# A change to a kernel

A Trainium2 kernel in raw Bass. Each change is traced through the code before it is run; then its result is given, and at the end why.

## The inputs

From the reference program:

~~~python
D_MODEL = 2048
BATCH = 1
SEQ = 256
DEPTH = 2
NORM_EPS = 1e-6
BLOCK = 128
LRU_WIDTH = 1024
LRU_BLOCKS = 8
LRU_BLOCK_DIM = LRU_WIDTH // LRU_BLOCKS
CONV_WIDTH = 4
LRU_C = 8.0
SWA_Q_HEADS = 16
SWA_KV_HEADS = 2
SWA_HEAD_DIM = 64
SWA_GROUP = SWA_Q_HEADS // SWA_KV_HEADS
SWA_WIDTH = SWA_Q_HEADS * SWA_HEAD_DIM
SWA_KV_WIDTH = SWA_KV_HEADS * SWA_HEAD_DIM
WINDOW = 128
EVEN_SPLITS = [LRU_WIDTH, LRU_WIDTH, SWA_WIDTH, SWA_KV_WIDTH, SWA_KV_WIDTH, SWA_WIDTH]
EVEN_IN = sum(EVEN_SPLITS)
EVEN_MIX = LRU_WIDTH + SWA_WIDTH
MLA_HEADS = 8
MLA_Q_RANK = 768
MLA_KV_RANK = 512
MLA_NOPE = 128
MLA_ROPE = 64
MLA_V = 128
MLA_WIDTH = MLA_HEADS * MLA_V
ROPE_THETA = 10000.0
DIFF_HEADS = 8
DIFF_QK = 64
DIFF_V = 2 * DIFF_QK
DIFF_QK_WIDTH = DIFF_HEADS * 2 * DIFF_QK
DIFF_WIDTH = DIFF_HEADS * DIFF_V
DIFF_LAYER_IDX = 1
DIFF_LAMBDA_INIT = 0.8 - 0.6 * math.exp(-0.3 * DIFF_LAYER_IDX)
ODD_IN = sum(ODD_SPLITS)
ODD_MIX = MLA_WIDTH + DIFF_WIDTH
GRID_W = 64
CTX_LEN = 256
def setup_inputs(seed=0):
    out = dict(first_inputs(seed))
    for name, value in second_inputs(seed + 1).items():
        if name != "x":
            out[name + "_2"] = value
    return out
def setup_inputs(seed=0):
    import zlib
    import numpy as np
    out = dict(_drawn_inputs(seed))
    spreads = {}
    factors = {'l0_gate_x_b': 8.0,
     'l0_gate_a_b': 8.0,
     'l0_sinks': 6.919,
     'l1_q_norm': 8.0,
     'l1_kv_norm': 8.0,
     'l1_lambda_q2': 4.414,
     'l1_lambda_k2': 3.03,
     'l1_subln': 4.736,
     'norm_w_2': 4.799,
     'final_norm_w_2': 2.816}
    for name, (base, spread) in spreads.items():
        noise = np.random.default_rng([zlib.crc32(name.encode()), seed]).standard_normal(out[name].shape)
        drawn = base * np.exp(spread * noise) if base else spread * noise
        out[name] = __import__('jax').numpy.asarray(drawn.astype(out[name].dtype))
    for name, factor in factors.items():
        out[name] = (out[name] * factor).astype(out[name].dtype)
    return out
~~~

## The kernel

This version passes the check below. Parts that the changes do not touch are left out, as marked.

~~~python
from contextlib import ExitStack
import numpy as np
import concourse.bass as bass
from concourse import mybir
F32 = mybir.dt.float32
F32R = mybir.dt.float32r
ALU = mybir.AluOpType
ACT = mybir.ActivationFunctionType
AX = mybir.AxisListType.X
ds = bass.ds
P = 128
T = 256
TT = T // P
# ... lines 14 to 17 left out
RING = 4
SLOT = 1152
LRU_W = 1024
SWA_Q, SWA_KV, SWA_D = 1024, 128, 64
# ... lines 22 to 25 left out
CQ_T, CKV_T = Q_RANK // P, KV_RANK // P
# ... lines 27 to 33 left out
STAGES = [("lru", 4, 8), ("kv", 1, 8), ("swa", 4, 8), ("out0", 4, 8),
          ("cq", 3, 8), ("diff", 4, 16), ("mla", 4, 8), ("out1", 4, 8),
          ("ret", 8, 16), ("four", 8, 8), ("out2", 4, 16), ("conv", 16, 16), ("out3", 4, 16)]
DMAS = {"lru": 2, "kv": 5, "swa": 2, "out0": 1, "cq": 1, "diff": 1, "mla": 1, "out1": 1,
        "ret": 2, "four": 2, "out2": 1, "conv": 1, "out3": 1}
COUNT = {s: n for s, n, _ in STAGES}
# ... lines 40 to 46 stand in the diff
for _s, _n, _p in STAGES:
    PIECE0[_s], BANK0[_s], FULL0[_s], LAND0[_s] = _g, _b, _f, _l
    _g, _b, _f = _g + _n * _p, _b + _n * len(BANKS[_s]), _f + _n * FULLS[_s]
    _l += _n * _p // RING * 16 * DMAS[_s]
# ... lines 51 to 57 stand in the diff
    ADA_AT[_at] = ADA_AT.get(_at, ()) + (_n,)
_first = [(s, i) for s in ("swa", "out0", "cq", "diff", "mla", "out1") for i in range(COUNT[s])]
for _n in range(8):
    _s, _i, _p = _where[ADA_K * (_n + 1) - 1]
    ADA_SUM[_first[_first.index((_s, _i)) + 1]] = _n
# ... lines 63 to 69 stand in the diff
    (0, 0), (0, 16), (0, 32), (0, 64), (0, 96), (0, 104), (0, 112), (0, 120))
ADA_B, G_Q, G_KV, G_SUB, C_X = (1, 0), (1, 96), (1, 102), (1, 106), (1, 107)
# ... lines 72 to 78 left out
    before = np.where(j > i, 0.0, NEG).astype(f)
# ... lines 80 to 96 left out
    first = np.concatenate([ident, band, full, np.concatenate([cos64, cos64], 0),
                            np.concatenate([sin64, sin64], 0), rot], 1)
# ... lines 99 to 116 left out
    return np.ascontiguousarray(first, dtype=f), np.ascontiguousarray(second, dtype=f)
def build(nc, d, out, stop_after=None):
    ctx = ExitStack()
    with ctx:
# ... lines 121 to 148 left out
        lru_c = sb("lru_c", [P, 4, 8])
# ... lines 150 to 157 left out
        k_raw = sb("k_rope_raw", [P, T])
# ... lines 159 to 168 left out
        acc_x2 = sb("acc_x2", [P, ADA_N])
# ... lines 170 to 190 left out
        zc = yt[:, 16:26, :]
# ... lines 192 to 197 left out
        PS = ctx.enter_context(nc.psum_tensor("banks", [P, 8, 512], F32))
        def bank(n):
# ... lines 200 to 205 stand in the diff
        s_par = [sem("first_params_landed"), sem("other_params_landed")]
        s_ident = sem("identity_landed")
# ... lines 208 to 214 left out
        s_free = sem("proj_banks_free")
        s_aw = [sem(f"ada_landed{k}") for k in range(ADA_RING)]
        s_au = sem("ada_piece_used")
        s_aps = sem("ada_cols_in_psum")
        s_acol = sem("ada_cols_read")
# ... lines 220 to 242 left out
        S = {}
        for stage, names in {
            "lru": ("conv", "gates", "gate", "tanh", "sig", "y"),
            "swa": ("gate", "scores", "max", "exp", "prob", "probT", "probT_sb", "o", "y"),
            "cq": ("squares", "sums", "mean", "root", "gained", "hi", "lo"),
            "diff": ("gate", "scores", "max", "exp", "prob", "probT", "probT_sb", "o", "sq", "sum", "mean", "root", "y"),
            "mla": ("gate", "rot", "rope", "scores", "max", "exp", "prob", "probT", "probT_sb", "o", "y"),
# ... lines 250 to 282 left out
        def ada_steps(stage, first, i, p):
# ... lines 284 to 287 left out
            if stage == "four" and 1 <= first < 5:
                return [(ADA_K * (i - 1 + ADA_FOUR) + q, q) for q in EIGHTHS.get(p, ())]
# ... lines 290 to 292 left out
        def ada_ring_of(stage):
            return {"ret": ada_ring2, "four": ada_ring3, "conv": ada_ring3}.get(stage, ada_ring)
# ... lines 295 to 307 stand in the diff
        FOURS = [(4 * q, 4) for q in range(4)]
        GROUPS = {"out0": FOURS, "out1": [FOURS[0], FOURS[2], FOURS[3], FOURS[1]]}
        GROUPS["out2"] = GROUPS["out3"] = [(2 * q, 2) for q in range(8)] + [(KT + f, n) for f, n in FOURS]
        MIX0 = {"out0": 0, "out1": 4, "out2": 8, "out3": 20}
        def out_cols(i):
            return i * -512 + (D - 512)
        NORM_OF = {"lru": 0, "cq": 1, "ret": 4, "conv": 5}
        def out_pair(stage, p):
            return (0, 1, 4, 5, 6, 7, 2, 3)[p] if stage == "out1" else p
# ... lines 317 to 422 left out
        lru_x = view(scr_a[:, 0:518], 2, 259)
        lru_xc, lru_g, lru_gi, lru_gr, lru_r, lru_u, lru_sg = (
            scr_a[:, 518 + 512 * n:1030 + 512 * n] for n in range(7))
        gate_w = scr_a[:, 4102:4614].rearrange("p (b w n) -> p b w n", b=2, w=2)
        swa_q, swa_g = scr_a[:, 0:512], scr_a[:, 512:1024]
# ... lines 428 to 440 left out
        four_u, four_g = scr_b[:, 0:512], scr_b[:, 512:1024]
# ... lines 442 to 445 left out
        gate_rows = scr_b[:, 2560:4608]
        gate_diag = view(scr_b[:, 0:2048], 16, P)
        out_t = view(scr_b[:, 0:1024], TT, 512)
        def pcol(which, n, width=1):
# ... lines 450 to 477 left out
        def bank_count(stage, i, n):
            return BANK0[stage] + len(BANKS[stage]) * i + n
# ... lines 480 to 497 left out
        def _(pool):
# ... lines 499 to 512 left out
            with pool.Fori(1, COUNT["lru"]) as i:
                pool.wait_ge(S["lru"]["gates"], i)
                gates(i)
            if wanted("ret"):
                pool.wait_ge(s_yl, MIX0["out1"] + len(GROUPS["out1"]))
                pool.dma_start(ctx_sb, d["ctx_2"].rearrange("o (t p) n -> p (o t) n", p=P)).then_inc(s_ctx, 16)
                pool.dma_start(gain_bc, d["final_norm_gain"].partition_broadcast(P)).then_inc(s_gain, 16)
                pool.wait_ge(s_acol, ADA_RET)
# ... lines 521 to 529 left out
            if wanted("out3"):
                pool.wait_ge(s_yl, MIX0["out3"] + len(GROUPS["out3"]))
                pool.dma_start(gain_bc, d["final_norm_w_2"].partition_broadcast(P)).then_inc(s_gain, 16)
        @block.scalar
        def _(sc):
            def split(stage):
                def run(i, hook, first=0):
                    for p in range(PIECES[stage]):
                        g = pieces_before(stage, i) + p
                        landed(sc, stage, i, p)
                        if not isinstance(g, int) or g >= RING:
                            sc.wait_ge(s_used, g - (RING - 1))
                        for dst, src in layouts(stage, i, p):
                            last = nc.scalar.activation(dst(w_hi[:, p % RING, :]), src(w_raw[:, p % RING, :]), ACT.Copy)
                        last.then_inc(s_hi, 1)
                        hook(p)
                return run
            def copy(dst, src, **k):
                return nc.scalar.activation(dst, src, ACT.Copy, **k)
# ... lines 549 to 575 left out
            def out_sums(stage):
                def added(i):
# ... lines 578 to 580 left out
                    else:
                        sc.wait_ge(s_added, (0 if stage == "out2" else COUNT["out2"]) + i + 1)
# ... lines 583 to 590 left out
            def mix(stage, q):
                kt, n = GROUPS[stage][q]
                dst, at = mix_dst(stage, kt)
                copy(dst[:, at:at + n, 0:T], yt[:, kt:kt + n, :]).then_inc(s_yh, 1)
            def mix_pair(i):
                copy(act2[:, ds(2 * i, 2), 0:T], yt[:, ds(2 * i, 2), :]).then_inc(s_yh, 1)
            def lru(p, i):
                s = S["lru"]
# ... lines 599 to 611 stand in the diff
                                             bias=pcol(GA_B, 2 * i + b))
# ... lines 613 to 625 stand in the diff
                if p == 2:
                    full(sc, "kv", 0, 2)
                    for h in range(4):
                        last = copy(kT4[:, h, :], halves(bank(A))[:, h // 2, :])
                    last.then_inc(s_free, 1)
                    for h in range(4):
                        last = copy(v4[:, h, :, :], bank(B)[:, 0:256].rearrange("p (t g n) -> p t g n", t=2, g=2)
                                    [:, :, h // 2, :])
                    last.then_inc(s_free, 1)
            def exps(s_tile, heads, done, sink=False):
# ... lines 636 to 640 left out
                for h in heads:
                    for b, (lo, hi) in enumerate(((0, 128), (128, 384))):
                        last = nc.scalar.activation(v[:, h, lo:hi], v[:, h, lo:hi], ACT.Exp,
# ... lines 644 to 646 left out
            def swa(p, i):
                s = S["swa"]
                if p == 2:
                    sc.wait_ge(s["y"], i + 1)
# ... lines 651 to 659 stand in the diff
                    for n in range(2):
                        sc.wait_ge(s["max"], 2 * i + n + 1)
                        exps(swa_s, (2 * n, 2 * n + 1), s["exp"], True)
                if p == 6:
                    sc.wait_ge(s["probT"], i + 1)
                    copy(view(swa_t, 4, 384), PS[:, 4:8, 0:384]).then_inc(s["probT_sb"], 1)
# ... lines 666 to 678 stand in the diff
            def cq_end(p, i=2):
                s = S["cq"]
                if p == 2:
                    cq_evac(2, True)
                    nc.scalar.drain()
                    nc.scalar.activation(cq_sq, zc, ACT.Square).then_inc(s["squares"], 1)
# ... lines 685 to 687 left out
                if p == 8:
                    sc.wait_ge(s["gained"], 1)
                    copy(cn[:, :, 0:T], zc).then_inc(s["hi"], 1)
            def diff(p, i):
                s = S["diff"]
                if p == 2:
                    if isinstance(i, int) and i == 0:
                        sc.wait_ge(S["cq"]["lo"], 1)
                    sc.wait_ge(s["y"], i + 1)
                    full(sc, "diff", i, 1)
                    copy(at_q, bank(A), scale=64 ** -0.5).then_inc(s_free, 1)
                    full(sc, "diff", i, 2)
                    copy(at_k, bank(B)).then_inc(s_free, 1)
# ... lines 701 to 721 left out
            def mla(p, i):
                s = S["mla"]
                if p == 2:
# ... lines 725 to 727 left out
                    copy(mla_qr0, PS[:, 4, 0:T], scale=MLA_SCALE).then_inc(s_free, 1)
                    copy(at_q, bank(A), scale=MLA_SCALE).then_inc(s_free, 1)
                    copy(at_k, bank(B)).then_inc(s_free, 1)
# ... lines 731 to 739 left out
            def ret(p, i):
                s = S["ret"]
                if p == 2:
                    sc.wait_ge(s["y"], i + 1)
                    full(sc, "ret", i, 1)
                    copy(ret_qk, bank(A)).then_inc(s_free, 1)
                    for t in range(TT):
                        full(sc, "ret", i, 2 + t)
                        copy(ret_vg[:, t, :], bank((C, B)[t])).then_inc(s_free, 1)
# ... lines 749 to 775 left out
                if p == 14:
                    sc.wait_ge(s["tokT"], i + 1)
                    copy(yt[:, ds(2 * i, 2), :], halves(bank(6))).then_inc(s["y"], 1)
            def four(p, i):
                s = S["four"]
# ... lines 781 to 789 stand in the diff
                    sc.wait_ge(s["cols"], i + 1)
                    copy(four_c, PS[:, 4:6, 0:T]).then_inc(s["cols_sb"], 1)
                if p == 6:
                    sc.wait_ge(s["rows"], i + 1)
                    copy(four_f, halves(bank(6))).then_inc(s["rows_sb"], 1)
# ... lines 795 to 803 left out
            def gate_rows_copy(n):
                sc.wait_ge(s_gb, n)
                copy(view(gate_rows, 4, 512), PS[:, 4:8, :]).then_inc(s_gr, 1)
# ... lines 807 to 826 left out
            def parameters():
# ... lines 828 to 833 left out
                nc.scalar.activation(nlam[:, :], nlam[:, :], ACT.Exp).then_inc(s_pe_, 1)
# ... lines 835 to 858 left out
            def decay_to_end():
                sc.wait_ge(s_dec, 1)
                nc.scalar.activation(state_w[:, :, :], state_w[:, :, :], ACT.Exp).then_inc(s_stw, 1)
# ... lines 862 to 873 left out
            split("lru")(0, placed({**first_steps, 7: [parameters]}))
            def second_lru(p):
                placed({5: [decay_ready]})(p)
# ... lines 877 to 883 stand in the diff
                def swa_and_mix(p, i):
                    swa(p, i)
                    if i == 1 and p in (0, 5):
                        sc.wait_ge(S["lru"]["y"], COUNT["lru"] + 1)
                        mix("out0", p // 5)
                stage_loop(sc, "swa", split("swa"), swa_and_mix, kv)
            if wanted("out0"):
                n = COUNT["swa"] - 1
                post0, sums0 = out_sums("out0")
                stage_loop(sc, "out0", split("out0"), post0, placed({
                    2: [step(swa, 2, n), projections_through("out0"), *mixes("out0", 2), step(swa, 4, n)],
                    5: [step(swa, 6, n)],
# ... lines 896 to 903 stand in the diff
                def mla_and_mix(p, i):
                    mla(p, i)
                    if i == COUNT["mla"] - 2 and p in (6, 7):
                        sc.wait_ge(s_used, pieces_before("mla", i + 1) + 4)
                        mix("out1", p - 6)
                stage_loop(sc, "mla", split("mla"), mla_and_mix, squeezed(diff, COUNT["diff"] - 1))
            if wanted("out1"):
                n = COUNT["mla"] - 1
                post1, sums1 = out_sums("out1")
                stage_loop(sc, "out1", split("out1"), post1, placed({
# ... lines 914 to 947 left out
            if wanted("out3"):
# ... lines 949 to 959 left out
                for h in range(2):
                    half = slice(h * D // 2, (h + 1) * D // 2)
                    copy(x[:, 0, half], gained[:, 0, half], scale=stat[:, 3, 0:1]).then_inc(s_first, 1)
        @block.vector
        def _(ve):
            drain = nc.vector.drain
            tt = nc.vector.tensor_tensor
            stt = nc.vector.scalar_tensor_tensor
            ts = nc.vector.tensor_scalar
            def ada_column(group):
# ... lines 970 to 974 left out
                r.then_inc(s_acol, 1)
# ... lines 976 to 991 left out
            def split(stage):
                def run(i, hook, first=0):
                    for p in range(PIECES[stage]):
                        g = pieces_before(stage, i) + p
                        ve.wait_ge(s_hi, g + 1)
                        for dst, src in layouts(stage, i, p):
                            last = tt(dst(w_lo[:, p % RING, :]), src(w_raw[:, p % RING, :]),
                                      dst(w_hi[:, p % RING, :]).bitcast(F32), ALU.subtract)
                        last.then_inc(s_lo, 1)
                        hook(p)
                        group = ada_group(stage, first, i)
                        if group and p == group[6]:
                            ada_column(group)
                        for a, k in ada_steps(stage, first, i, p):
                            ada_step(stage, a, k)
                return run
            def root(k):
# ... lines 1009 to 1012 left out
                ts(stat[:, 1, :], stat[:, 0, :], 1.0 / D, EPS, ALU.mult, ALU.add).then_inc(s_n["mean"], 1)
# ... lines 1014 to 1079 left out
            def mix(stage, q):
                kt, n = GROUPS[stage][q]
                dst, at = mix_dst(stage, kt)
# ... lines 1083 to 1089 left out
            def lru(p, i):
                s = S["lru"]
                if p == 2:
                    ve.wait_ge(s_free, bank_count("lru", i, 1))
                    xc = halves(lru_xc)
                    for b in range(2):
                        ts(xc[:, b, :], lru_x[:, b, 3:259], pcol(CONV_W, 24 + 2 * i + b),
                           pcol(CONV_B, 2 * i + b), ALU.mult, ALU.add)
                    for tap in range(3):
                        drain()
                        for b in range(2):
                            last = stt(xc[:, b, :], lru_x[:, b, tap:tap + T], pcol(CONV_W, 8 * tap + 2 * i + b),
                                       xc[:, b, :], ALU.mult, ALU.add)
                    last.then_inc(s["conv"], 1)
# ... lines 1104 to 1125 stand in the diff
            def kv(p, i=0):
                pass
            def scores_max(s_tile, heads, mask, first_bank, done, sink=None):
                h0, n = heads[0], len(heads)
                v = s_tile.rearrange("p (h c) -> p h c", c=384)[:, h0:h0 + n, :]
                tt(v, PS[:, first_bank + h0:first_bank + h0 + n, 0:384],
                   mask.unsqueeze(1).broadcast_to([P, n, 384]), ALU.add)
# ... lines 1133 to 1142 left out
                ts(soft[:, 1, both], soft[:, 0, both], -1.0, None, ALU.mult).then_inc(done, 1)
# ... lines 1144 to 1155 left out
            def swa(p, i):
# ... lines 1157 to 1169 left out
                if p == 7:
                    ve.wait_ge(s["o"], i + 1)
                    ve.wait_ge(s["gate"], i + 1)
                    tt(yt[:, ds(2 * i + 8, 2), :], halves(bank(4)), halves(swa_g), ALU.mult).then_inc(s["y"], 1)
            def cq_end(p, i=2):
                s = S["cq"]
                if p == 6:
                    ve.wait_ge(s["sums"], 1)
                    ts(cq_r[:, 0, :], PS[:, 5, 0:T], 1.0 / Q_RANK, EPS, ALU.mult, ALU.add)
                    ts(cq_r[:, 1, :], PS[:, 7, 0:T], 1.0 / KV_RANK, EPS, ALU.mult, ALU.add).then_inc(s["mean"], 1)
# ... lines 1180 to 1193 left out
                if p == 9:
                    ve.wait_ge(s["hi"], 1)
                    tt(cn[:, :, T:2 * T], zc, cn[:, :, 0:T].bitcast(F32), ALU.subtract).then_inc(s["lo"], 1)
            def diff(p, i):
# ... lines 1198 to 1201 left out
                if p == 9:
# ... lines 1203 to 1209 left out
                    tt(v[:, :, 0, :], v[:, :, 0, :], v[:, :, 1, :], ALU.add).then_inc(s["prob"], 1)
                if p == 14:
                    ve.wait_ge(s["sum"], i + 1)
                    ts(dif_r, bank(5), 1.0 / 128, EPS, ALU.mult, ALU.add).then_inc(s["mean"], 1)
                if p == 15:
# ... lines 1215 to 1220 left out
                    tt(yt[:, ds(2 * i + 8, 2), :], halves(dif_o), halves(at_g), ALU.mult).then_inc(s["y"], 1)
            def mla(p, i):
                s = S["mla"]
                if p == 2:
# ... lines 1225 to 1228 left out
                    tt(mla_qr, mla_qr, mla_qr0, ALU.add).then_inc(s["rope"], 1)
# ... lines 1230 to 1235 left out
                if p == 7:
                    ve.wait_ge(s["o"], i + 1)
                    ve.wait_ge(s["gate"], i + 1)
                    tt(yt[:, ds(2 * i, 2), :], halves(bank(5)), halves(at_g), ALU.mult).then_inc(s["y"], 1)
            def ret(p, i):
                s = S["ret"]
                if p == 0:
                    ts(ret_D, rel_up, lg[:, ds(i, 1)], None, ALU.mult)
                    drain()
                    stt(ret_D, rel_dn, lg[:, ds(i + RET_H, 1)], ret_D, ALU.mult, ALU.add).then_inc(s["arg"], 1)
                if p == 4:
# ... lines 1247 to 1250 left out
                    tt(ret_qk, ret_qk, ret_tmp, ALU.add).then_inc(s["rope"], 1)
                if p == 5:
# ... lines 1253 to 1255 left out
                    tt(halves(ret_xi), halves(ret_xi), q2, ALU.mult).then_inc(s["scaled"], 1)
                if p == 8:
                    ve.wait_ge(s["scores"], i + 1)
                    stt(ret_tmp, bank(7), K_SCALE, ret_D, ALU.mult, ALU.mult).then_inc(s["decayed"], 1)
                if p == 9:
                    ve.wait_ge(s["sq"], i + 1)
                    ts(ret_stat[:, 1, :], ret_stat[:, 0, :], 1.0 / T, EPS, ALU.mult, ALU.add).then_inc(s["mean"], 1)
# ... lines 1263 to 1271 left out
            def four(p, i):
                s = S["four"]
                if p == 0:
                    ve.wait_ge(S["ret"]["y"], COUNT["ret"] + 1)
                    ve.wait_ge(s_free, bank_count("four", i, 1))
# ... lines 1277 to 1279 left out
                if p == 7:
                    ve.wait_ge(s["o"], i + 1)
                    ve.wait_ge(s["gate"], i + 1)
                    tt(yt[:, ds(2 * i + 16, 2), :], halves(bank(7)), halves(four_g), ALU.mult).then_inc(s["y"], 1)
            def conv(p, i):
                s = S["conv"]
                if p == 2:
                    ve.wait_ge(s_free, bank_count("conv", i, 2))
# ... lines 1288 to 1293 left out
                if p == 8:
# ... lines 1295 to 1297 left out
                    for tap, src, dst in ((1, (0, 64), (0, 64)), (0, (0, 63), (1, 64)), (2, (1, 64), (0, 63))):
                        for b in range(2):
                            w = pcol(CONV3_W, 32 * tap + 2 * i + b)
                            zs, vs = z[:, b, :, src[0]:src[1]], v[:, b, :, dst[0]:dst[1]]
                            if tap == 1:
                                ts(vs, zs, w, None, ALU.mult)
                            else:
                                stt(vs, zs, w, vs, ALU.mult, ALU.add)
                        drain()
                    tt(yt[:, ds(2 * i, 2), :], halves(bank(4)), halves(conv_y), ALU.mult).then_inc(s["y"], 1)
            def out_of(stage):
                def add(p, i):
                    if p != 2:
                        return
                    if stage in ("out0", "out1"):
# ... lines 1313 to 1324 stand in the diff
                    tt(xs, xs, out_t, ALU.add).then_inc(s_added, 1)
                    if stage == "out3":
                        drain()
                        ve.wait_ge(s_gain, 32)
                        tt(gained[:, :, ds(out_cols(i), 512)], xs,
                           gain_bc[:, ds(out_cols(i), 512)].unsqueeze(1).broadcast_to([P, TT, 512]), ALU.mult)
                return add
# ... lines 1332 to 1341 left out
                ve.sem_inc(S["conv"][name], 1)
# ... lines 1343 to 1363 left out
            def parameters():
# ... lines 1365 to 1367 left out
                e, z, z2, acc = (lru_c[:, k, :] for k in (1, 2, 3, 0))
# ... lines 1369 to 1377 left out
                ts(acc, z2, 1.0 / 17, None, ALU.mult)
                for k in range(15, 1, -2):
                    drain()
                    stt(acc, acc, 1.0 / k, z2, ALU.add, ALU.mult)
                drain()
                stt(acc, acc, 1.0, z, ALU.add, ALU.mult)
                ts(e, pc[:, 0, LAM[1]:LAM[1] + 8], -1.0, 0.0, ALU.mult, ALU.max)
                drain()
                ts(acc, acc, 2.0, None, ALU.mult)
# ... lines 1387 to 1392 stand in the diff
                drain()
            norm0 = (0, lambda f: pcol(G_L0, f), None, act)
# ... lines 1395 to 1397 left out
            def second_norm():
                add0(2, COUNT["out0"] - 1)
# ... lines 1400 to 1426 left out
            def decay_weights():
                ve.wait_ge(s_stw, 1)
                ts(state_w[:, :, :], state_w[:, :, :], K_SCALE, None, ALU.mult).then_inc(s_stw, 1)
# ... lines 1430 to 1441 left out
            split("lru")(0, placed({**steps, 5: [*steps[5], lambda_sums], 6: [*steps[6], clear_history]}))
            def second_lru(p):
# ... lines 1444 to 1450 stand in the diff
                def swa_and_mix(p, i):
                    swa(p, i)
                    if i == 1 and p in (1, 6):
                        mix("out0", p // 6)
                stage_loop(ve, "swa", split("swa"), swa_and_mix, kv)
            if wanted("out0"):
                n = COUNT["swa"] - 1
                add0 = out_of("out0")
                stage_loop(ve, "out0", split("out0"), add0, placed({
# ... lines 1460 to 1462 left out
                split("cq")(0, placed(norm_steps(second_norm, *norm1)))
# ... lines 1464 to 1506 left out
                split("conv")(0, placed(norm_steps(last_block, *norm5)))
# ... lines 1508 to 1510 left out
            if wanted("out3"):
# ... lines 1512 to 1522 left out
                for h in range(2):
                    half = slice(h * D // 2, (h + 1) * D // 2)
                    ts(x[:, 1, half], gained[:, 1, half], stat[:, 3, 1:2], None, ALU.mult).then_inc(s_second, 1)
        @block.tensor
        def _(te):
            mm = nc.tensor.matmul
            def features(out, slot, c, a, kt, start, stop):
                hi, lo = w_hi[:, slot, c:c + P], w_lo[:, slot, c:c + P]
                mm(out, hi, a[:, kt, 0:T], start=start, stop=False, skip_group_check=True)
                mm(out, hi, a[:, kt, T:2 * T], start=False, stop=False, skip_group_check=True)
                return mm(out, lo, a[:, kt, 0:T], start=False, stop=stop, skip_group_check=True)
            def tokens(out, slot, c, n, a, kt, t, start, stop):
                return tokens_of(out, w_hi[:, slot, c:c + n], w_lo[:, slot, c:c + n], a, kt, t, start, stop)
            def tokens_of(out, hi, lo, a, kt, t, start, stop):
                ah, al = a[:, kt, t * P:(t + 1) * P], a[:, kt, T + t * P:T + (t + 1) * P]
                mm(out, ah, hi, start=start, stop=False, skip_group_check=True)
                mm(out, ah, lo, start=False, stop=False, skip_group_check=True)
# ... lines 1540 to 1549 stand in the diff
                    te.wait_ge(s_n["tile"], NORM_BANKS[NORM_OF[stage]] + BANKS[stage][n - 1] + 1)
            def half(b, n):
                return PS[:, b, n * T:(n + 1) * T]
            def project(stage, i, p):
                slot = p % RING
# ... lines 1555 to 1557 left out
                if stage in ("lru", "swa", "cq", "four"):
                    partial = stage == "cq" and isinstance(i, int) and i == 2
                    n = 384 if partial else 512
# ... lines 1561 to 1567 stand in the diff
                        if last and q == 1:
                            filled(r)
                    return r
                if stage == "kv":
                    if first:
                        enter(stage, i, 2)
                    for t in range(2):
# ... lines 1575 to 1579 left out
                        for k in range(TT):
                            r = tokens(PS[:, B, k * P:(k + 1) * P], slot, t * 384 + 256, P, act, 2 * p + t, k,
                                       st and k == 0, sp_)
                    return r
                if stage in GROUPS:
                    for k in range(TT):
                        if first:
# ... lines 1587 to 1593 stand in the diff
                    return r
                if stage == "diff":
                    for b, c in ((A, 0), (B, 256), (C, 768)):
                        if first:
                            enter(stage, i, 1 + b)
                        for q in range(2):
                            r = features(half(b, q), slot, c + q * P, act, p, first and q == 0, last)
# ... lines 1601 to 1607 left out
                if stage == "mla":
# ... lines 1609 to 1616 left out
                    if p < 6:
                        if p == 4:
                            enter(stage, i, 5)
                        for t in range(2):
                            kt = CQ_T + 2 * (p - 4) + t
# ... lines 1622 to 1629 left out
                    for t in range(3):
                        kt = 3 * (p - 6) + t
# ... lines 1632 to 1668 left out
            def ada_sums(group):
                n, _, bank, x_sum, c_sum, _, _ = group
                te.wait_ge(s_au, ADA_K * (n + 1))
                for c, acc in enumerate((x_sum, c_sum) if c_sum is not None else (x_sum,)):
                    for b in range(4):
                        at = 500 + 4 * c + b
# ... lines 1675 to 1689 left out
            def norm(k, src, first, others):
                diag = norm_scratch(k)[1]
                def pair(b):
                    if k == 4:
                        te.wait_ge(s_n["tile"], NORM_BANKS[3] + b + 1)
                    for f in (2 * b, 2 * b + 1):
                        for t in range(TT):
                            c = (f % 2) * T + t * P
                            dst, tokens = PS[:, b, c:c + P], src[:, t, f * P:(f + 1) * P]
# ... lines 1699 to 1736 left out
            def lru(p, i):
# ... lines 1738 to 1747 left out
            def kv(p, i=0):
# ... lines 1749 to 1766 left out
            def swa(p, i):
                s = S["swa"]
                if p == 0:
                    te.wait_ge(s_free, bank_count("swa", i, 1))
# ... lines 1771 to 1799 left out
            def diff(p, i):
                s = S["diff"]
                q, k = halves(at_q), halves(at_k)
                if p == 1:
                    te.wait_ge(s_free, all_left("diff", i))
# ... lines 1805 to 1822 left out
            def mla(p, i):
# ... lines 1824 to 1826 left out
                if p == 0:
                    te.wait_ge(s_free, bank_count("mla", i, 2))
# ... lines 1829 to 1831 left out
                if p == 1:
                    te.wait_ge(s_free, bank_count("mla", i, 4))
# ... lines 1834 to 1854 left out
            def ret(p, i):
# ... lines 1856 to 1866 left out
                if p == 5:
                    te.wait_ge(s["rope"], i + 1)
                    te.wait_ge(s_acol, i + ADA_RET + 1)
# ... lines 1870 to 1873 left out
                if p == 7:
# ... lines 1875 to 1878 left out
                    for t in range(TT):
                        at = slice(t * P, (t + 1) * P)
# ... lines 1881 to 1885 left out
                if p == 12:
                    te.wait_ge(s["tok"], i + 1)
                    for e in range(2):
                        for t in range(TT):
                            r = nc.tensor.transpose(PS[:, 6, e * T + t * P:e * T + (t + 1) * P],
                                                    halves(ret_tok)[:, t, e * P:(e + 1) * P], ident[:, :])
                    r.then_inc(s["tokT"], 1)
            def four(p, i):
                s = S["four"]
                if p == 1:
                    te.wait_ge(s["folded"], i + 1)
                    te.wait_ge(s["y"], i + 1)
                    u = halves(four_u)
                    for n, (part, first) in enumerate(((four_e, 0), (four_o, T))):
# ... lines 1900 to 1906 left out
                if p == 3:
# ... lines 1908 to 1910 left out
                            r = mm(half(6, e), four_c[:, n, e * P:(e + 1) * P], dft_fold[:, n, :], start=n == 0,
                                   stop=n == 1, skip_group_check=True)
# ... lines 1913 to 1918 stand in the diff
                            r = mm(half(7, e), fno[:, c, e * P:(e + 1) * P], four_f[:, c, :], start=c == 0,
# ... lines 1920 to 1933 left out
            def gates_rows(n):
                te.wait_ge(s_acol, ADA_CONV if n == 1 else ADA_END)
# ... lines 1936 to 1963 left out
            if wanted("cq"):
                def first_columns():
                    te.wait_ge(s_free, all_left("out0", 2))
                    te.wait_ge(s_acol, 2)
                norm(1, x, first_columns, lambda: te.wait_ge(s_free, BANK0["cq"]))
                run("cq")(0, nothing, 0)
                run("cq")(1, nothing, 1)
                run("cq")(2, nothing, 2)
            if wanted("diff"):
                stage_loop(te, "diff", run("diff"), diff, cq_end)
# ... lines 1974 to 1980 stand in the diff
            if wanted("ret"):
                def context():
                    te.wait_ge(s_ctx, 16)
                    te.wait_ge(s_acol, ADA_RET)
                def tokens_scaled():
                    te.wait_ge(s_fin, TT)
                norm(3, ctx_sb, context, lambda: te.wait_ge(s_free, BANK0["ret"]))
# ... lines 1988 to 1996 left out
            if wanted("conv"):
                def first_columns():
                    te.wait_ge(s_added, COUNT["out2"] - 1)
                    te.wait_ge(s_gr, 1)
                    te.wait_ge(s_acol, ADA_CONV)
                norm(5, x, first_columns, lambda: te.wait_ge(s_added, COUNT["out2"]))
# ... lines 2003 to 2023 left out
~~~

## The check

Each version is built for the chip and then run in the instruction-level simulator with its race detector on. The run must end, and the outputs must be finite and agree with the reference within bounds. A version can fail by a data race, a semaphore race, a deadlock, NaN or inf, wrong values, a read of memory that it has not written, or a refusal by the build. The simulator fills memory that was never written with NaN and refuses most reads of bytes that still belong to an earlier tile.

## Change 1, to the kernel above

~~~diff
--- before.py
+++ after.py
@@ -40,7 +40,8 @@
 PIECES = {s: p for s, _, p in STAGES}
 BANKS = {"diff": (0, 1, 2, 3), "mla": (2, 4, 0, 1, 3), "ret": (0, 2, 1, 3, 4), "conv": (0, 1, 2, 3)}
 BANKS = {s: BANKS.get(s, (0, 1)) for s, _, _ in STAGES}
-OUT_BANKS = {"out0": ((2, 3), (0, 1)), "out1": ((2, 3), (0, 1)), "out2": ((2, 3), (0, 1)), "out3": ((0, 1), (2, 3))}
+PAIRS = {"lru": ((0, 1), (2, 3)), "swa": ((2, 3), (0, 1)), "cq": ((0, 1), (2, 3)), "four": ((2, 3), (0, 1)),
+         "out0": ((2, 3), (0, 1)), "out1": ((2, 3), (0, 1)), "out2": ((2, 3), (0, 1)), "out3": ((0, 1), (2, 3))}
 FULLS = {s: 0 if s == "mla" else len(b) - 1 for s, b in BANKS.items()}
 PIECE0, BANK0, FULL0, LAND0 = {}, {}, {}, {}
 _g = _b = _f = _l = 0
@@ -51,7 +52,8 @@
 ADA_RING, ADA_N, ADA_K = 4, 512, D // P
 _units = [("swa", i, (0, 1, 5, 6)) for i in range(4)] + [("out0", i, range(8)) for i in (1, 2, 3)]
 _units += [("cq", i, range(8)) for i in (1, 2)] + [("diff", i, (0, 1, 2, 3, 4, 9, 10, 11, 12, 13)) for i in range(4)]
-_units += [("mla", i, (4, 5, 5, 5, 6, 6, 6, 7)) for i in (1, 2, 3)] + [("out1", 1, range(8))]
+_units += [("mla", i, (4, 5, 5, 6, 6, 7)) for i in (1, 2, 3)]
+_units += [("out1", 0, (1, 3, 3, 4, 4, 5)), ("out1", 1, range(8))]
 ADA_AT, ADA_SUM = {}, {}
 _where = [(s, i, p) for s, i, ps in _units for p in ps]
 for _n, _at in enumerate(_where):
@@ -63,7 +65,7 @@
 SIXTEENTHS = {2: (0,), 3: (1, 2), 4: (3,), 5: (4, 5), **{p: (p,) for p in range(6, 16)}}
 EIGHTHS = {2: (0, 1), 3: (2, 3, 4), 4: (5, 6, 7), 5: (8, 9, 10), 6: (11, 12, 13), 7: (14, 15)}
 ADA_RET, ADA_FOUR, ADA_CONV, ADA_END = 8, 16, 20, 24
-LOOPS = {s: [(i, i + 1) for i in range(COUNT[s])] for s in ("swa", "out0", "cq", "diff", "mla", "out1", "four",
+LOOPS = {s: [(i, i + 1) for i in range(COUNT[s])] for s in ("lru", "swa", "out0", "cq", "diff", "mla", "out1", "four",
                                                                 "out2", "out3")}
 LOOPS["conv"] = [(0, 1), (1, 2), (2, 5), (5, 6), (6, 9), (9, 16)]
 G_L0, G_L1, G_MOD, CONV_W, CONV_B, GX_B, GA_B, LAM = (
@@ -200,6 +202,8 @@
             return PS[:, n, :]
         def half_of(b, n):
             return PS[:, b, n * T:(n + 1) * T]
+        def pair_bank(stage, i, n):
+            return bank(PAIRS[stage][i % 2][n])
         def halves(ap):
             return ap.rearrange("p (k n) -> p k n", k=2)
         A, B, C, E0 = 0, 1, 2, 4
@@ -295,13 +299,13 @@
         def ada_group(stage, first, i):
             if (stage, first) in ADA_SUM:
                 n = ADA_SUM[stage, first]
-                at = (7, 10, 13) if stage == "diff" else (2, 3, 6) if stage == "cq" else (7, 5, 7)
+                at = (7, 10, 13) if stage == "diff" else (6, 3, 6) if stage == "cq" else (7, 5, 7)
                 return n, 4 * n, at[0], acc_x[:, n % 2, :], acc_c[:, n % 2, :], at[1], at[2]
             if stage == "ret" and first > 0 or stage == "four" and first == 0:
                 n = i - 1 if stage == "ret" else COUNT["ret"] - 1
                 return n + ADA_RET, 4 * n + 48, 7, acc_x2, None, 0, 2
             if stage == "four" and 2 <= first < 6:
-                return i - 2 + ADA_FOUR, 4 * (i - 2) + 32, 2, acc_x2, None, 0, 2
+                return i - 2 + ADA_FOUR, 4 * (i - 2) + 32, 7, acc_x2, None, 2, 3
             if stage == "conv" and 2 <= first < 6:
                 return i - 2 + ADA_CONV, 4 * (i - 2) + 80, 7, acc_x2, None, 0, 2
             return None
@@ -599,13 +603,13 @@
                 if p == 2:
                     sc.wait_ge(s["y"], i + 1)
                     full(sc, "lru", i, 1)
-                    copy(lru_x[:, :, 3:259], halves(bank(A))).then_inc(s_free, 1)
+                    copy(lru_x[:, :, 3:259], halves(pair_bank("lru", i, 0))).then_inc(s_free, 1)
                     full(sc, "lru", i, 2)
-                    copy(lru_g, bank(B)).then_inc(s_free, 1)
+                    copy(lru_g, pair_bank("lru", i, 1)).then_inc(s_free, 1)
                 if p == 3:
                     nc.scalar.drain()
                     nc.scalar.activation(lru_sg, lru_g, ACT.Sigmoid).then_inc(s["gate"], 1)
-                if p == 4:
+                if p == 5:
                     sc.wait_ge(s["gates"], i + 1)
                     for b in range(2):
                         nc.scalar.activation(halves(lru_gr)[:, b, :], halves(bank(5))[:, b, :], ACT.Sigmoid,
@@ -613,13 +617,16 @@
                     for b in range(2):
                         nc.scalar.activation(halves(lru_gi)[:, b, :], halves(bank(4))[:, b, :], ACT.Sigmoid,
                                              bias=pcol(GX_B, 2 * i + b))
-                if p == 5:
+                if p == 6:
                     nc.scalar.drain()
+                    for b in range(2):
+                        nc.scalar.activation(halves(lru_r)[:, b, :], halves(lru_gr)[:, b, :], ACT.Exp,
+                                             scale=lru_c[:, 1, ds(2 * i + b, 1)])
                     for b in range(2):
                         last = nc.scalar.activation(halves(lru_gr)[:, b, :], halves(lru_gr)[:, b, :], ACT.Tanh,
                                                     scale=lru_c[:, 0, ds(2 * i + b, 1)])
                     last.then_inc(s["tanh"], 1)
-                if p == 6:
+                if p == 7:
                     nc.scalar.drain()
                     nc.scalar.activation(lru_u, lru_gr, ACT.Sqrt, scale=-1.0).then_inc(s["sig"], 1)
             def kv(p, i=0):
@@ -651,9 +658,9 @@
                     copy(swa_k, kT4[:, ds(i, 1), :].rearrange("p a n -> p (a n)"))
                     copy(swa_v, v4[:, ds(i, 1), :, :].rearrange("p a t n -> p (a t) n"))
                     full(sc, "swa", i, 1)
-                    copy(swa_q, bank(A), scale=SWA_D ** -0.5).then_inc(s_free, 1)
+                    copy(swa_q, pair_bank("swa", i, 0), scale=SWA_D ** -0.5).then_inc(s_free, 1)
                     full(sc, "swa", i, 2)
-                    copy(swa_g, bank(B)).then_inc(s_free, 1)
+                    copy(swa_g, pair_bank("swa", i, 1)).then_inc(s_free, 1)
                     nc.scalar.drain()
                     nc.scalar.activation(swa_g, swa_g, ACT.Silu).then_inc(s["gate"], 1)
                 if p == 4:
@@ -666,13 +673,13 @@
             def cq_evac(i, last):
                 full(sc, "cq", i, 1)
                 if not last:
-                    copy(zc[:, ds(4 * i, 2), :], halves(bank(A))).then_inc(s_free, 1)
+                    copy(zc[:, ds(4 * i, 2), :], halves(pair_bank("cq", i, 0))).then_inc(s_free, 1)
                     full(sc, "cq", i, 2)
-                    copy(zc[:, ds(4 * i + 2, 2), :], halves(bank(B))).then_inc(s_free, 1)
+                    copy(zc[:, ds(4 * i + 2, 2), :], halves(pair_bank("cq", i, 1))).then_inc(s_free, 1)
                 else:
-                    copy(zc[:, 8:10, :], halves(bank(A))).then_inc(s_free, 1)
+                    copy(zc[:, 8:10, :], halves(pair_bank("cq", i, 0))).then_inc(s_free, 1)
                     full(sc, "cq", i, 2)
-                    copy(k_raw[:, :], PS[:, B, 0:T]).then_inc(s_free, 1)
+                    copy(k_raw[:, :], pair_bank("cq", i, 1)[:, 0:T]).then_inc(s_free, 1)
             def cq(p, i):
                 if p == 2:
                     cq_evac(i, False)
@@ -781,9 +788,9 @@
                 if p == 2:
                     sc.wait_ge(s["y"], i + 1)
                     full(sc, "four", i, 1)
-                    copy(four_u, bank(A)).then_inc(s_free, 1)
+                    copy(four_u, pair_bank("four", i, 0)).then_inc(s_free, 1)
                     full(sc, "four", i, 2)
-                    copy(four_g, bank(B)).then_inc(s_free, 1)
+                    copy(four_g, pair_bank("four", i, 1)).then_inc(s_free, 1)
                     nc.scalar.drain()
                     nc.scalar.activation(four_g, four_g, ACT.Silu).then_inc(s["gate"], 1)
                 if p == 4:
@@ -877,7 +884,7 @@
                 lru(p, 0)
                 placed({7: [conditions]})(p)
             split("lru")(1, second_lru)
-            with sc.Fori(2, COUNT["lru"]) as i:
+            for i in range(2, COUNT["lru"]):
                 split("lru")(i, lambda p: lru(p, i - 1))
             if wanted("kv"):
                 split("kv")(0, lambda p: lru(p, COUNT["lru"] - 1))
@@ -896,8 +903,7 @@
                     6: [y_ready("swa"), *mixes("out0", 3)]}))
             if wanted("cq"):
                 split("cq")(0, placed(after_out(1, sums0)))
-                with sc.Fori(1, 2) as i:
-                    split("cq")(i, lambda p: cq(p, i - 1))
+                split("cq")(1, lambda p: cq(p, 0))
                 split("cq")(2, lambda p: cq(p, 1))
             if wanted("diff"):
                 stage_loop(sc, "diff", split("diff"), diff, cq_end)
@@ -1104,22 +1110,17 @@
                 if p == 4:
                     ve.wait_ge(s["gate"], i + 1)
                     tt(lru_g, lru_g, lru_sg, ALU.mult)
-                if p == 5:
+                if p == 6:
                     ve.wait_ge(s["tanh"], i + 1)
-                    ts(lru_r, lru_gr, -1.0, 1.0, ALU.mult, ALU.add)
-                    drain()
-                    nc.vector.reciprocal(lru_r, lru_r)
-                    drain()
+                    tt(lru_gi, lru_gi, lru_xc, ALU.mult)
                 if p == 7:
-                    tt(lru_gi, lru_gi, lru_xc, ALU.mult)
                     ve.wait_ge(s["sig"], i + 1)
-                    stt(lru_u, lru_u, 2.0, lru_r, ALU.mult, ALU.mult)
-                    stt(lru_gr, lru_gr, 1.0, lru_r, ALU.add, ALU.mult)
+                    stt(lru_u, lru_r, 1.0, lru_u, ALU.add, ALU.mult)
                     drain()
                     tt(lru_u, lru_u, lru_gi, ALU.mult)
                     drain()
                     for b in range(2):
-                        nc.vector.tensor_tensor_scan(halves(lru_xc)[:, b, :], halves(lru_gr)[:, b, :],
+                        nc.vector.tensor_tensor_scan(halves(lru_xc)[:, b, :], halves(lru_r)[:, b, :],
                                                      halves(lru_u)[:, b, :], 0.0, ALU.mult, ALU.add)
                     drain()
                     tt(yt[:, ds(2 * i, 2), :], halves(lru_xc), halves(lru_g), ALU.mult).then_inc(s["y"], 1)
@@ -1313,12 +1314,12 @@
                         for t in range(TT):
                             full(ve, stage, i, t + 1)
                             xs = x[:, t, ds(out_cols(i), 512)]
-                            tt(xs, xs, bank(OUT_BANKS[stage][i % 2][t]), ALU.add).then_inc(s_free, 1)
+                            tt(xs, xs, bank(PAIRS[stage][i % 2][t]), ALU.add).then_inc(s_free, 1)
                         return
                     ve.wait_ge(s_gr, 1 if stage == "out2" else 2)
                     for t in range(TT):
                         full(ve, stage, i, t + 1)
-                        tt(out_t[:, t, :], bank(OUT_BANKS[stage][i % 2][t]), gate_rows[:, ds(out_cols(i), 512)], ALU.mult)\
+                        tt(out_t[:, t, :], bank(PAIRS[stage][i % 2][t]), gate_rows[:, ds(out_cols(i), 512)], ALU.mult)\
                             .then_inc(s_free, 1)
                     drain()
                     xs = x[:, :, ds(out_cols(i), 512)]
@@ -1387,6 +1388,7 @@
                 drain()
                 tt(acc, acc, e, ALU.add)
                 drain()
+                ts(e, acc, -8.0, None, ALU.mult)
                 ts(acc, acc, -4.0, None, ALU.mult).then_inc(s_pc, 1)
             def clear_history():
                 nc.vector.memset(lru_x, 0.0)
@@ -1444,7 +1446,7 @@
                 lru(p, 0)
                 placed({3: [other_columns], 4: [parameters]})(p)
             split("lru")(1, second_lru)
-            with ve.Fori(2, COUNT["lru"]) as i:
+            for i in range(2, COUNT["lru"]):
                 split("lru")(i, lambda p: lru(p, i - 1))
             if wanted("kv"):
                 split("kv")(0, lambda p: lru(p, COUNT["lru"] - 1))
@@ -1540,10 +1542,16 @@
                 return mm(out, al, hi, start=False, stop=stop, skip_group_check=True)
             def enter(stage, i, n):
                 v = bank_count(stage, i - 1, n) if not isinstance(i, int) or i > 0 else BANK0[stage]
-                if stage in OUT_BANKS:
-                    first = {"out0": BANK0["swa"], "out1": BANK0["out1"], "out2": BANK0["four"],
-                             "out3": bank_count("conv", COUNT["conv"] - 1, n)}
-                    v = first[stage] if i == 0 else BANK0[stage] if i == 1 else bank_count(stage, i - 2, n)
+                if stage in PAIRS:
+                    first = {"lru": (0, 0), "swa": (bank_count("lru", 3, n), BANK0["swa"]),
+                             "out0": (bank_count("swa", 2, n), bank_count("swa", 3, n)),
+                             "cq": (BANK0["cq"], BANK0["cq"]), "out1": (BANK0["out1"], BANK0["out1"]),
+                             "four": (bank_count("ret", 7, 2 * n), BANK0["four"]),
+                             "out2": (bank_count("four", 6, n), bank_count("four", 7, n)),
+                             "out3": (bank_count("conv", 15, n), BANK0["out3"])}
+                    v = first[stage][i] if i < 2 else bank_count(stage, i - 2, n)
+                if stage == "kv":
+                    v = bank_count("lru", 2, n)
                 if not isinstance(v, int) or v > 0:
                     te.wait_ge(s_free, v)
                 if isinstance(i, int) and i == 0 and stage in NORM_OF:
@@ -1561,7 +1569,7 @@
                     for q in range(4 if not partial else 3):
                         if first and q % 2 == 0:
                             enter(stage, i, 1 + q // 2)
-                        out = PS[:, A + q // 2, (q % 2) * T:(q % 2 + 1) * T]
+                        out = halves(pair_bank(stage, i, q // 2))[:, q % 2, :]
                         for t in range(2):
                             r = features(out, slot, t * n + q * P, act, 2 * p + t,
                                          first and t == 0 and q % 2 == 0, last and t == 1)
@@ -1587,7 +1595,7 @@
                             enter(stage, i, 1 + k)
                         for t in range(2):
                             a, kt = mix_dst(stage, 2 * out_pair(stage, p) + t)
-                            r = tokens(bank(OUT_BANKS[stage][i % 2][k]), slot, t * 512, 512, a, kt, k,
+                            r = tokens(bank(PAIRS[stage][i % 2][k]), slot, t * 512, 512, a, kt, k,
                                        first and t == 0, last and t == 1)
                         if last and k < TT - 1:
                             filled(r)
@@ -1913,6 +1921,8 @@
                     r.then_inc(s["rows"], 1)
                 if p == 5:
                     te.wait_ge(s["rows_sb"], i + 1)
+                    if 2 <= i < 6:
+                        te.wait_ge(s_acol, i - 2 + ADA_FOUR + 1)
                     te.wait_ge(s_fno, 16 * i + 16)
                     for e in range(2):
                         for c in range(2):
@@ -1974,7 +1984,7 @@
                 stage_loop(te, "mla", run("mla"), mla, squeezed(diff, COUNT["diff"] - 1))
             if wanted("out1"):
                 n = COUNT["mla"] - 1
-                te.wait_ge(s_acol, 7)
+                te.wait_ge(s_acol, 6)
                 mla(0, n)
                 mla(1, n)
                 stage_loop(te, "out1", run("out1"), none, placed({2: [step(mla, 4, n)], 4: [step(mla, 6, n)]}))
~~~

### Trace

**1. The diff, hunk by hunk.**
- `PAIRS` replaces `OUT_BANKS`. lru, swa, cq and four now alternate between PSUM banks 0,1 and 2,3.
- `_units`: mla gives six steps per i instead of eight, and out1 0 gets six.
- `LOOPS` gains "lru". `pair_bank` is added.
- `ada_group`: the cq sums go from bank 2 to bank 6. Those of four 2..5 go from bank 2 to bank 7, with pieces (0, 2) becoming (2, 3).
- Scalar lru: gates move to p 5, Exp and Tanh to p 6, Sqrt to p 7. `lru_c[:, 1]` is a new operand.
- Evacuations of swa, cq and four use `pair_bank`. The lru and cq loops are unrolled.
- Vector lru: the reciprocal is gone and the scan reads `lru_r`. `parameters` writes `e`.
- `enter` has new `s_free` values, and the projections write through `PAIRS`.
- Tensor four p 5 has a new `s_acol` wait. The wait before out1 goes from 7 to 6.

**2. Unit count.** swa 16, out0 24 (40), cq 16 (56), diff 40 (96), mla 18 (114), out1 6 + 8 (128). That is 8 groups of 16. Index 111 falls in mla 3, so group 6 is summed at out1 0. Index 127 falls in out1 1, so group 7 stays at out1 2. Before `mla(0, 3)` groups 0..5 are complete, so `te.wait_ge(s_acol, 6)` can be met, and 7 could not be. Group 6 uses `acc_x[:, 0]` while later steps fill `acc_x[:, 1]`. Its bank 7 sum at out1 0 p 5 follows `step(mla, 6, n)` at p 4.

**3. `enter`, lru to swa.** s_free counts: lru 1..8, kv 9..10, swa from 11.
- lru 2 (banks 0,1) waits for 1 and 2, lru 3 for 3 and 4.
- kv (banks 0,1) waits for `bank_count("lru", 2, 2)` = 6, which is lru 2's evacuation.
- swa 0 (banks 2,3) waits for 7 and 8, lru 3's. swa 1 (0,1) waits for 10, kv's. swa 2 waits for 11 and 12.
- out0 0 (2,3) waits for swa 2, and out0 1 (0,1) for swa 3.

Each wait names the bank's last owner. Where the early parameter transposes of lru 0 and 1 land is left out.

**4. `enter`, cq.** cq 1 writes banks 2,3, which held transposed norm tiles. Do those reads come first? cq 0 consumes every activation tile, and those are made from the norm banks, so its pieces 2 and 3 already depend on the reads. The bank 6 sum in cq 2 also waits for `s_au` 48, which the Vector engine reaches in cq 1, after the norm. The next bank 6 writer is diff's scores, behind cq's "lo". No conflict.

**5. `enter`, ret to out2.** ret's order is (0, 2, 1, 3, 4): bank 2 is its second release and bank 3 its fourth. `2 * n` gives 2 and 4, correct for four 0. four 1 waits for all of ret. out2 0 and 1 wait for four 6 (2,3) and four 7 (0,1). All match.

**6. lru arithmetic.** With t = tanh(-4Xr), the old decay (1+t)/(1-t) equals exp(-8Xr), the new `lru_r`. The old factor 2·sqrt(-t)/(1-t) equals (1+a)·sqrt(-t), the new `stt`. `e` is written from `acc` before `acc` is scaled, and the following `ts` raises `s_pc`. Exp reads `lru_gr` before Tanh overwrites it on the same engine. The Vector engine waits for "tanh" and "sig", which cover `lru_r`. The p 7 drain stands between `lru_gi` and its use. The values hold.

**7. The new `s_acol` wait in four.** Hook index i runs in stage i + 1, since it evacuates stage i. Stage F sums group F - 2 + 16, so its column read brings `s_acol` to F + 15 = i + 16. The added line waits for i + 15, and only for i from 2 to 5. It is one group short, and absent for i = 1 (stage 2). Is bank 7 then overwritten while the column is read? The column read is issued at piece 3. The projections of pieces 4 and 5 need `s_lo` from later Vector instructions, so that read comes earlier, although the exact Tensor wait is left out. The wait is weak but the bank is probably covered.

**8. Bank 7 at piece 2.** The previous reader is `four(7, i - 1)`. Tensor hook p 1 does `te.wait_ge(s["y"], i + 1)`, which covers it before the sum at p 2.

**9. acc_x2 in four.** `ada_group` returns `acc_x2, None, 2, 3`, so Tensor sums at piece 2 and Vector reads the column at piece 3. There is one `acc_x2`, `[P, ADA_N]`. Vector order in a piece is `hook(p)`, then `ada_column` if p is group[6], then `ada_steps`. `ada_steps` for `1 <= first < 5` returns `ADA_K * (i - 1 + ADA_FOUR) + q` for q in `EIGHTHS[p]`, and `EIGHTHS` begins with `2: (0, 1)`.

Stage 1: steps 256..271 fill `acc_x2` for group 16.
Stage 2, old: sum at piece 0. Vector at piece 2 ran the column, behind the sum, and only then steps q = 0, 1 of group 17.
Stage 2, new: at piece 2 there is no column, so Vector goes straight to steps 272 and 273, which belong to group 17. Tensor at its own piece 2 waits for `s_au >= 16 * 17` = 272 and reads `acc_x2` for group 16. That count is already met at the end of stage 1, and it holds nothing back on the Vector side.

**10. Does anything else hold Vector at piece 2?** It waits for `s_hi` of piece 2 and the ada landing. `s_hi` comes from Scalar, which for piece 2 needs pieces only up to the previous stage's sixth to be used. Tensor may be several pieces behind. The first step of group 17 then overwrites `acc_x2` before or during the matmuls for group 16. Stages 3 and 4 repeat it. Stage 5 has no steps. The body of `ada_step` is left out, so a wait on `s_aps` there is not visible. The old placement, steps beginning exactly at the column's piece, shows the column as the guard.

**11. Weighing.** Bank rotation, lru algebra and group counts hold. The forecast failure is the unordered read and write of `acc_x2` in four 2..4: the sum moved to piece 2 and the column to piece 3 while the steps stayed at piece 2. It should be met as a data race, with wrong modulation columns behind it. The short `s_acol` wait ranks second. A pass would need a guard in the unprinted `ada_step`.

Verdict before the run: it fails with a data race (chance of passing: 22 in 100).

### Result

The version failed with a data race.

~~~text
RaceCondition: Single-core race (core 0)
READ(acc_x2) without proper synchronization with prior op WRITE(acc_x2) which is DVE instruction #1403, but this READ is only synchronized with DVE instructions through #1400.
Prior Instruction I-7649 : DVE TensorScalarPtr wait:S[ada_landed1]>=1104 out=[dt.float32@acc_x2_set:[[512, 128], [1, 512]]] in=[dt.float32@const_b_set+2048:[[3716, 128], [1, 512]], dt.float32@silu_c_set+1:[[32, 128], [1, 1]], dt.float32@acc_x2_set:[[512, 128], [1, 512]]] op0=AluOpType.mult reverse0=False op1=AluOpType.add reverse1=False apply_transpose=False is_tensor_scalar_addr=False is_scalar_tensor_tensor=True is_tensor_tensor_scan=False negate_second_output=False  update:S[ada_piece_used]++1
Current Instruction I-16762 :  PE Matmult wait:S[ada_piece_used]>=272 out=[dt.float32@banks_set+4084:[[4096, 128], [1, 1]]] in=[dt.float32@ones_set:[[128, 128], [1, 1]], dt.float32@acc_x2_set:[[512, 128], [1, 128]]] start_tensor_calc=True stop_tensor_calc=True tile_size=(128, 128) tile_position=(0, 0) 
~~~

## Trying a fix

Steps 9 and 10 found it. `ada_landed1` >= 1104 is slot 1's 69th landing, so DVE #1403 is step 273, group 17. PE's `ada_piece_used` >= 272 sum reads `acc_x2` unordered with it. The column must precede piece 2's steps; step 7's short wait is mended too.

~~~diff
--- before.py
+++ after.py
@@ -306,5 +306,5 @@
                 return n + ADA_RET, 4 * n + 48, 7, acc_x2, None, 0, 2
             if stage == "four" and 2 <= first < 6:
-                return i - 2 + ADA_FOUR, 4 * (i - 2) + 32, 7, acc_x2, None, 2, 3
+                return i - 2 + ADA_FOUR, 4 * (i - 2) + 32, 7, acc_x2, None, 2, 2
             if stage == "conv" and 2 <= first < 6:
                 return i - 2 + ADA_CONV, 4 * (i - 2) + 80, 7, acc_x2, None, 0, 2
@@ -1922,6 +1922,6 @@
                 if p == 5:
                     te.wait_ge(s["rows_sb"], i + 1)
-                    if 2 <= i < 6:
-                        te.wait_ge(s_acol, i - 2 + ADA_FOUR + 1)
+                    if 1 <= i < 5:
+                        te.wait_ge(s_acol, i + ADA_FOUR)
                     te.wait_ge(s_fno, 16 * i + 16)
                     for e in range(2):
~~~

Vector now reads the column at piece 2, likely behind a wait for the sum, before steps 272 and 273. The sum stays at piece 2, after the `s["y"]` wait that clears bank 7. Of Vector's `s_lo`, Tensor needs at most piece 2's, raised before the column, so no cycle is visible. The corrected wait asks for 17 to 20 at piece 5, after those columns. The chief risk is a second race in the bank rotation or the early lru parameters. Chance of passing: 77 in 100.

The patched version passed the check.

The run confirms that with the column at piece 2 the race on `acc_x2` is gone and no cycle arises; the patched version was not run on a chip. The patch cures the fault and keeps the bank 7 move. It gives up the one-piece gap between sum and column. Starting `EIGHTHS` at piece 3, with the column left at piece 3 ahead of that piece's steps, is another way; it was not run. The corrected `s_acol` wait was not tested alone, so its need is unproven. The column's wait for the sum was a guess at left-out lines, marked "likely"; the pass supports it, though the lines are not printed.

## Why change 1 failed

A single buffer that another engine reads may take the next group's first write only after the last read of the previous group has been waited for. The sum's own wait on `s_au` says that its data are ready; it does not hold Vector back. Before the change the column at piece 2 stood ahead of that piece's steps in Vector's program order.

A chip is exposed too: the Trainium skill's overview says engines run independently and unsynchronised access to the same memory is a real hazard. No run on a chip is shown.

The trace in hindsight. The forecast was right. Step 9 decided it: the order within a piece, the steps left at piece 2, and a wait already met.

Step 10 says "the previous stage's sixth". For piece 2 the wait is `s_used` >= 8F - 1, counted from the first piece of `four`, whose last piece has index 6, the seventh. It also passed over Vector's wait at p 0 on `bank_count("four", i, 1)`, a closer bound that still leaves Tensor room to lag.

Step 10 left `ada_step` open as unprinted; the result settles that no wait there orders this pair. Step 7's weak `s_acol` wait is corrected in the patched version, but no run showed it failing. Step 7's argument from `s_lo`, step 3's transposes and step 2's claim about bank 7 lean partly on left-out lines.

To carry over. When a change moves the read of a single accumulator to a later piece, list the next group's first writes beside it. Check that the consumer's completion is waited for before them, since a "data ready" count does not hold back the next writer.
